# A change to a kernel

A Trainium2 kernel in Tile for eight cores. Each change is traced through the code before it is run; then its result is given, and at the end why.

## The inputs

From the reference program:

~~~python
D_MODEL = 2048
BATCH = 1
SEQ = 256
DEPTH = 1
CTX_LEN = 256
GRID_W = 64
N_DELTA_HEADS = 8
HEAD_DIM = 128
D_DELTA = N_DELTA_HEADS * HEAD_DIM
D_CONV = D_MODEL - D_DELTA
SHORT_CONV_W = 5
CONFORMER_CONV_W = 31
CHUNK = 64
D_FF = -(-(8 * D_MODEL) // (3 * 256)) * 256
EPS = 1e-6
V_END = 3 * D_DELTA
STATE_END = V_END + 4 * N_DELTA_HEADS
Z_END = STATE_END + D_DELTA
D_IN = Z_END + 2 * D_CONV
kernel_name = "hybrid_deltanet_conformer_dit_layer"
_drawn_inputs = setup_float32
def setup_float32(seed: int = 0) -> dict:
    key = jax.random.key(0)
    ks = jax.random.split(key, 24)
    f32 = jnp.float32
    nrm = lambda k, shape, s: jax.random.normal(k, shape, f32) * s
    gain = lambda k, shape: 1.0 + 0.02 * jax.random.normal(k, shape, f32)
    dt = jnp.exp(jax.random.uniform(ks[10], (DEPTH, 2, N_DELTA_HEADS), f32, math.log(1e-3), math.log(1e-1)))
    return {
        "x": nrm(ks[0], (BATCH, SEQ, D_MODEL), 1.0),
        "c": nrm(ks[1], (BATCH, D_MODEL), 1.0),
        "ctx": nrm(ks[2], (BATCH, CTX_LEN, D_MODEL), 1.0),
        "c_ctx": nrm(ks[3], (D_MODEL,), 1.0),
        "w_mod": nrm(ks[4], (DEPTH, D_MODEL, 6 * D_MODEL), 0.5 * D_MODEL ** -0.5),
        "b_mod": nrm(ks[5], (DEPTH, 6 * D_MODEL), 0.02),
        "mix_norm_pre": gain(ks[6], (DEPTH, D_MODEL)),
        "mix_norm_post": gain(ks[7], (DEPTH, D_MODEL)),
        "w_in": nrm(ks[8], (DEPTH, D_MODEL, D_IN), D_MODEL ** -0.5),
        "qkv_conv": nrm(ks[9], (DEPTH, SHORT_CONV_W, 3 * D_DELTA), SHORT_CONV_W ** -0.5),
        "a_log": jnp.log(jax.random.uniform(ks[11], (DEPTH, 2, N_DELTA_HEADS), f32, 1.0, 16.0)),
        "dt_bias": dt + jnp.log(-jnp.expm1(-dt)),
        "delta_out_norm": gain(ks[12], (DEPTH, HEAD_DIM)),
        "conf_dw": nrm(ks[13], (DEPTH, CONFORMER_CONV_W, D_CONV), CONFORMER_CONV_W ** -0.5),
        "conf_ln_w": gain(ks[14], (DEPTH, D_CONV)),
        "conf_ln_b": nrm(ks[15], (DEPTH, D_CONV), 0.02),
        "w_out": nrm(ks[16], (DEPTH, D_MODEL, D_MODEL), D_MODEL ** -0.5),
        "ffn_norm_pre": gain(ks[17], (DEPTH, D_MODEL)),
        "ffn_norm_post": gain(ks[18], (DEPTH, D_MODEL)),
        "w_gate": nrm(ks[19], (DEPTH, D_MODEL, D_FF), D_MODEL ** -0.5),
        "w_up": nrm(ks[20], (DEPTH, D_MODEL, D_FF), D_MODEL ** -0.5),
        "w_down": nrm(ks[21], (DEPTH, D_FF, D_MODEL), D_FF ** -0.5),
    }
def setup_float32(seed=0):
    import zlib
    import numpy as np
    out = dict(_drawn_inputs(seed))
    spreads = {}
    factors = {'c_ctx': 3.967,
     'mix_norm_pre': 6.905,
     'mix_norm_post': 8.0,
     'delta_out_norm': 22.418,
     'conf_ln_w': 64.0,
     'conf_ln_b': 64.0,
     'ffn_norm_pre': 20.721,
     'ffn_norm_post': 33.372}
    for name, (base, spread) in spreads.items():
        noise = np.random.default_rng([zlib.crc32(name.encode()), seed]).standard_normal(out[name].shape)
        drawn = base * np.exp(spread * noise) if base else spread * noise
        out[name] = jnp.asarray(drawn.astype(out[name].dtype))
    for name, factor in factors.items():
        out[name] = (out[name] * factor).astype(out[name].dtype)
    return out
def setup_inputs():
    return {k: jnp.asarray(v).astype(jnp.bfloat16) for k, v in setup_float32(0).items()}
~~~

## The kernel

This version passes the check below. Parts that the changes do not touch are left out, as marked.

~~~python
import numpy as np
import ml_dtypes
from concourse import mybir, bass
BF = mybir.dt.bfloat16
F32 = mybir.dt.float32
ACT = mybir.ActivationFunctionType
ALU = mybir.AluOpType
G8 = [list(range(8))]
ALL = ("core_a", "core_b", "hbm")
KT = 16
LEVELS = [2, 4, 8, 16, 32, 64]
def input_shard_spec():
    return {
        "a_log": (None, None, ALL),
        "dt_bias": (None, None, ALL),
        "conf_dw": (None, None, ALL),
        "conf_ln_w": (None, ALL),
        "conf_ln_b": (None, ALL),
        "w_gate": (None, None, ALL),
        "w_up": (None, None, ALL),
        "w_down": (None, ALL, None),
    }
def _consts():
    i = np.arange(128)
    r, c = i[:, None], i[None, :]
    ident = np.eye(128)
    neg_f = np.where(c > r, -30000.0, 0.0)
    neg_b = np.where(c < r, -30000.0, 0.0)
    same = (r // 2) == (c // 2)
    m1_f = np.where(same & (r > c), -1.0, 0.0)
    m1_b = np.where(same & (r < c), -1.0, 0.0)
    cols = [ident, neg_f, neg_b, m1_f, m1_b, r <= c, r >= c, r > c, r < c]
    for s in LEVELS:
        rb, cb = r // s, c // s
# ... lines 35 to 39 left out
    cb16 = np.concatenate(cols, axis=1).astype(ml_dtypes.bfloat16)
    sel = np.broadcast_to(np.eye(8, dtype=np.float32)[:, None, :], (8, 128, 8)).copy()
    return cb16, sel
def kernel(tc, ins, outs):
    nc = tc.nc
    V, S, T, GP, SY = nc.vector, nc.scalar, nc.tensor, nc.gpsimd, nc.sync
# ... lines 46 to 50 left out
    with contextlib.ExitStack() as es:
# ... lines 52 to 60 left out
        def ps(shape, dt=F32, name="ps"):
            return ppool.tile(shape, dt, tag="ps", name=name)
        def pi(shape, dt=F32, name="pi"):
            return ipool.tile(shape, dt, tag="pi", name=name)
        rr = [0]
        def pany(shape, dt=F32):
            rr[0] += 1
            return (ps, pi, pf, ps, pi, pf, ps, pi)[rr[0] % 8](shape, dt)
        def pf(shape, dt=F32, name="pf"):
            return fpool.tile(shape, dt, tag="pf", name=name)
        def one(shape, dt=F32, name=None):
            return spool.tile(shape, dt, name=name)
        def tmp(shape, dt=F32, name=None):
            return tpool.tile(shape, dt, tag="f2k", name=name)
        def ex(shape, name):
            return xpool.tile(shape, BF, tag="ex", name=name)
        def exh(shape, name):
            return xpool.tile(shape, BF, tag="exh", bufs=4, name=name)
        def big(shape, name):
            return apool.tile(shape, BF, tag="a", name=name)
        ET = mybir.EngineType
# ... lines 82 to 92 left out
        def vload(eng, n):
            t, r = (v1, n) if n < 3 else (v1b, n - 3)
            eng.dma_start(out=t[r * 16 : r * 16 + 16, :], in_=vrows[n].rearrange("(k p) -> k p", p=128))
        cb = cpool.tile([128, cb16.shape[1]], BF, name="cb")
# ... lines 97 to 101 left out
        S.dma_start(out=cb[:, 0:128], in_=cb_d[:, 0:128])
        vload(S, 2)
        pid = SY.partition_id()
        for j in range(1, 4):
            src = xf if j < 2 else cf
            SY.dma_start(out=xall[:, j, :], in_=src[0, (j % 2) * 128 : (j % 2) * 128 + 128, :])
        w_in = ins["w_in"]
        wba = one([128, KT, 32], BF, "wba")
        wm = ins["w_mod"]
        def wmod_load(t, i, sec, parts=1):
            kk = KT // parts
            for q in range(parts):
                SY.dma_start(
                    out=t[:, q * kk : q * kk + kk, i * 256 : i * 256 + 256],
                    in_=wm[0, q * kk * 128 : (q + 1) * kk * 128, bass.ds(pid * 256 + sec * 2048, 256)].rearrange(
                        "(k p) c -> p k c", p=128
                    ),
                )
        pig = GP.partition_id()
        v2 = one([58, 128], BF, "v2")
        bmod = ins["b_mod"][0, :].rearrange("(s d) -> s d", s=6)
        for b in range(2):
            GP.dma_start(out=v2[b * 6 : b * 6 + 6, :], in_=bmod[:, bass.ds(pig * 256 + b * 128, 128)])
        for n in range(3):
            GP.dma_start(out=v2[12 + n * 5 : 17 + n * 5, :], in_=ins["qkv_conv"][0, :, bass.ds(pig * 128 + n * 1024, 128)])
        GP.dma_start(out=v2[27:58, :], in_=ins["conf_dw"][0, :, :])
        wm1 = big([128, KT, 512], "wm1")
        hrow = one([1, 4], BF, "hrow")
# ... lines 130 to 133 left out
        def win_load(name, off, gate=None):
            t = wpool.tile([128, KT, 128], BF, tag="w", name=name)
            if gate is not None:
                V.tensor_copy(t[:, 0, 0:1], gate)
            SY.dma_start(out=t[:], in_=w_in[0, :, bass.ds(pid * 128 + off, 128)].rearrange("(k p) c -> p k c", p=128))
            return t
        ident = cb[:, 0:128]
        negf, negb = cb[:, 128:256], cb[:, 256:384]
        m1 = [cb[:, 384:512], cb[:, 512:640]]
        LEb, GEb, GTb, LTb = [cb[:, 640 + i * 128 : 768 + i * 128] for i in range(4)]
        mhalf = cpool.tile([128, 4], F32, name="mhalf")
        V.memset(mhalf[:], -0.5)
        eps6 = cpool.tile([128, 2], F32, name="eps6")
        V.memset(eps6[:, 0:1], 1e-6)
        V.memset(eps6[:, 1:2], 1.28e-10)
        ones_b = cpool.tile([128, 128], BF, name="ones_b")
        V.memset(ones_b[:], 1.0)
        o128 = cpool.tile([128, 128], BF, name="o128")
        o2048 = cpool.tile([128, 128], BF, name="o2048")
        o13 = cpool.tile([128, 128], BF, name="o13")
# ... lines 154 to 158 left out
        qpad = one([128, 1, 260], BF, "qpad")
        upad = one([128, 4, 94], BF, "upad")
        for t in (kpad, vpad, qpad, upad):
            V.memset(t[:], 0.0)
        Yb = [[one([128, 4, 128], BF, f"Yb{l}{d}") for d in range(2)] for l in range(3)]
# ... lines 164 to 166 left out
        p1 = ps([128, 32], BF)
        T.transpose(p1[:], v1[0:32, :], ident[0:32, 0:32])
        V.tensor_copy(vec[:, 0:32], p1[:])
        cth = one([128, 32], F32, "cth")
        S.activation(cth[:], vec[:, 0:32], ACT.Tanh, scale=0.5)
        csb = one([128, KT, 2], BF, "csb")
        V.tensor_scalar(vec[:, 0:32], vec[:, 0:32], 0.5, None, op0=ALU.mult)
# ... lines 174 to 183 left out
        rsx = one([128, 4], F32, "rsx")
        junkt = exh([128, 2, 1024], "junkt")
        xnT = big([128, KT, 512], "xnT")
        def x_stat(j):
            S.activation(junkt[:, 0], xall[:, j, 0:1024], ACT.Square, scale=2048.0**-0.5, accum_out=ssx[:, 0, j : j + 1])
            V.scalar_tensor_tensor(
                junkt[:, 1],
                xall[:, j, 1024:],
                1.0 / 2048,
                xall[:, j, 1024:],
                op0=ALU.mult,
                op1=ALU.mult,
                accum_out=ssx[:, 1, j : j + 1],
            )
        def x_comb(j):
            js = slice(j, j + 1)
            V.scalar_tensor_tensor(rsx[:, js], ssx[:, 0, js], 1e-6, ssx[:, 1, js], op0=ALU.add, op1=ALU.add)
            GP.tensor_tensor(rsx[:, js], rsx[:, js], mhalf[:, 0:1], op=ALU.pow)
        def x_scale(j):
            V.tensor_scalar(xall[:, j, :], xall[:, j, :], rsx[:, j : j + 1], None, op0=ALU.mult)
        pts = {}
        def x_trp(j):
            for kk in range(4):
                pt = (ps, pi, ps, pi)[kk]([128, 4, 128], BF)
                for i in range(4):
                    k = kk * 4 + i
                    T.transpose(pt[:, i, :], xall[:, j, k * 128 : k * 128 + 128], ident)
                pts[j, kk] = pt
        def x_ev(j):
            for kk in range(4):
                dst = xnT[:, kk * 4 : kk * 4 + 4, j * 128 : j * 128 + 128]
                if kk % 2 == 0:
                    S.copy(dst, pts[j, kk][:])
                else:
                    V.tensor_copy(dst, pts[j, kk][:])
        x_stat(0)
        V.tensor_copy(wm1[:, 0, 0:1], csb[:, 0, 0:1])
        wmod_load(wm1, 0, 0, 2)
        wmod_load(wm1, 1, 1, 2)
        SY.dma_start(out=wba[:], in_=w_in[0, :, 3072:3104].rearrange("(k p) c -> p k c", p=128))
        wk = wpool.tile([128, KT, 128], BF, tag="w", name="wk")
        def wk_load(h):
            SY.dma_start(
                out=wk[:, h * 8 : h * 8 + 8, :],
                in_=w_in[0, h * 1024 : h * 1024 + 1024, bass.ds(pid * 128 + 1024, 128)].rearrange("(k p) c -> p k c", p=128),
            )
        wk_load(0)
        x_comb(0)
        x_stat(1)
        x_scale(0)
        x_comb(1)
        x_stat(2)
        x_trp(0)
        x_scale(1)
        x_comb(2)
        x_ev(0)
        x_trp(1)
        x_stat(3)
        x_scale(2)
        x_comb(3)
        x_ev(1)
        x_trp(2)
        p2 = pf([128, 58], BF)
        T.transpose(p2[:], v2[:], ident[0:58, 0:58])
        vec2 = one([128, 58], F32, "vec2")
        V.tensor_copy(vec2[:], p2[:])
        bmt = one([128, 12], F32, "bmt")
        V.tensor_copy(bmt[:].rearrange("p (s b) -> p s b", b=2), vec2[:, 0:12].rearrange("p (b s) -> p s b", b=2))
        bm = bmt[:]
        hv = one([128, 18], F32, "hv")
        V.tensor_scalar(hv[:, 0:15], vec2[:, 12:27], 0.5, None, op0=ALU.mult)
        x_scale(3)
        x_ev(2)
        pm = pf([128, 4, 2])
        for i in range(4):
            for k in range(KT):
                T.matmul(
                    pm[:, i, :],
                    lhsT=wm1[:, k, i * 128 : i * 128 + 128],
                    rhs=csb[:, k, :],
                    start=(k == 0),
                    stop=(k == KT - 1),
                )
        dg = one([128, 15, 128], BF, "dg")
        def diag_g(i):
            V.tensor_scalar(dg[:, i, :], ident, hv[:, i : i + 1], None, op0=ALU.mult)
        for i in (5, 6, 7, 8):
            diag_g(i)
        ml1 = one([128, 8], F32, "ml1")
        V.tensor_tensor(
            ml1[:].rearrange("p (a b) -> p a b", b=2),
            pm[:],
            bm[:, 0:4].unsqueeze(2).to_broadcast([128, 4, 2]),
            op=ALU.add,
        )
        x_trp(3)
        x_ev(3)
        dwv = one([128, 31], F32, "dwv")
        V.tensor_copy(dwv[:], vec2[:, 27:58])
        for l in range(3):
            for d in range(2):
                GP.memset(Yb[l][d][:], 0.0)
        p1 = ps([128, 16], BF)
        T.transpose(p1[:], v1[32:48, :], ident[32:48, 32:48])
        V.tensor_copy(vec[:, 32:48], p1[:])
        mpre = vec[:, 32:48]
        p3 = pi([128, 4])
        T.matmul(p3[:], lhsT=ones_b[0:1, :], rhs=hrow[:], start=True, stop=True)
        hb = one([128, 4], F32, "hb")
        V.tensor_copy(hb[:], p3[:])
        ea = one([128, 2], F32, "ea")
        S.activation(ea[:], hb[:, 0:2], ACT.Exp)
        pw_ = ps([128, 512])
        for i in range(5):
            T.matmul(pw_[:], lhsT=ident, rhs=xnT[:, i, :], start=True, stop=True)
        mg1 = one([128, 8, 4, 2], F32, "mg1")
        def allgather(dst, src, pat="R p f -> S p R f"):
            with tc.collective(replica_groups=G8, shared_outs=[dst], sems=1) as cc:
                (r,) = cc.sems
                inc = cc.remote_dma_broadcast_einops(dst, src, remote_sem=r, repeat=pat)
                cc.wait_inc(r, inc, acquire=[dst])
        emt.__exit__(None, None, None)
        allgather(mg1[:].rearrange("p r a b -> p r (a b)"), ml1[:])
        V.tensor_copy(wk[:, 8, 0:1], ml1[:, 0:1])
        wk_load(1)
        wg = win_load("wgt", 3104 + 2048, ml1[:, 0:1])
        SY.dma_start(out=cb[:, 128:], in_=cb_d[:, 128:])
        for n in range(3, 6):
            vload(SY, n)
        for n, key in enumerate(("conf_ln_w", "conf_ln_b", "delta_out_norm")):
            SY.dma_start(out=v1b[48 + n : 49 + n, :], in_=ins[key][0:1, :])
        wa = win_load("wa", 3104 + 1024)
        wv = win_load("wv", 2048)
        wq = win_load("wq", 0)
        wz = win_load("wz", 3104)
        emt = tc.manual_schedule(engines={ET.DVE, ET.Activation})
        emt.__enter__()
        dc = ex([128, 31, 128], "dct")
        def diag_c(i):
            GP.tensor_scalar(dc[:, i, :], ident, dwv[:, i : i + 1], None, op0=ALU.mult)
        for i in (9, 10, 11):
            diag_g(i)
        sA = one([128, 2, 16], F32, "sA")
        for w in range(2):
            V.scalar_tensor_tensor(
                sA[:, w, :].rearrange("p (r b) -> p r b", b=2),
                mg1[:, :, 2:4, w],
                1.0,
                mpre.rearrange("p (r b) -> p r b", b=2),
                op0=ALU.add,
                op1=ALU.mult,
            )
        hT = big([128, KT, 512], "hT")
        pk = pf([128, 512])
        pba = [ps([128, 32]) for _ in range(4)]
        for k in range(KT):
            for w in range(2):
                sl = slice(w * 256, w * 256 + 256)
                a, b = sA[:, w, k : k + 1], mg1[:, k // 2, k % 2, w : w + 1]
                if w == 0 or k % 3 == 0:
                    V.tensor_scalar(hT[:, k, sl], xnT[:, k, sl], a, b, op0=ALU.mult, op1=ALU.add)
                else:
                    S.activation(hT[:, k, sl], xnT[:, k, sl], ACT.Identity, bias=b, scale=a)
            for j in range(4):
                T.matmul(
                    pba[j][:], lhsT=hT[:, k, j * 128 : j * 128 + 128], rhs=wba[:, k, :], start=(k == 0), stop=(k == KT - 1)
                )
            T.matmul(pk[:], lhsT=wk[:, k, :], rhs=hT[:, k, :], start=(k == 0), stop=(k == KT - 1))
        for i in (12, 13, 14, 0, 1, 2, 3, 4):
            diag_g(i)
        emt.__exit__(None, None, None)
        def proj(w, n, m=128):
            p = pf([m, n])
            for k in range(KT):
                T.matmul(p[:], lhsT=w[:, k, :], rhs=hT[:, k, 0:n], start=(k == 0), stop=(k == KT - 1))
            return p
        def conv(p, pad, n, dgi, pool):
            nb = n // 256
            S.copy(pad[:, :, 2:258], p[:].rearrange("p (b t) -> p b t", b=nb))
            pc = pool([128, n])
            for t in range(5):
                T.matmul(
                    pc[:].rearrange("p (b t) -> p b t", b=nb),
                    lhsT=dg[:, dgi * 5 + t, :],
                    rhs=pad[:, :, t : t + 256],
                    start=(t == 0),
                    stop=(t == 4),
                )
            return pc
        def silu2(pc, n, name):
            th = tmp([128, n], F32, name + "th")
            S.activation(th[:], pc, ACT.Tanh)
            r = one([128, n], BF, name + "T2")
            V.scalar_tensor_tensor(r[:], th[:], 1.0, pc, op0=ALU.add, op1=ALU.mult)
            return r
        for i in range(31):
            diag_c(i)
        with tc.manual_schedule(engines={ET.Activation}):
            bam = one([128, 4, 4, 8], F32, "bam")
            for j in range(4):
                V.tensor_tensor(
                    bam[:, j],
                    pba[j][:].rearrange("p (y h) -> p y h", h=8),
                    selt[:].unsqueeze(1).to_broadcast([128, 4, 8]),
                    op=ALU.mult,
                )
            S.copy(kpad[:, :, 2:258], pk[:].rearrange("p (b t) -> p b t", b=2))
            bas = one([128, 4, 4], F32, "bas")
            V.tensor_reduce(
                bas[:].rearrange("p j y -> p (j y)"),
                bam[:].rearrange("p j y h -> p (j y) h"),
                axis=mybir.AxisListType.X,
                op=ALU.add,
            )
            gx = one([128, 4, 4], F32, "gx")
            V.tensor_scalar(gx[:, 0:2], bas[:, :, 0:2].rearrange("p j d -> p d j"), -1.0, None, op0=ALU.mult)
            V.tensor_tensor(
                gx[:, 2:4],
                bas[:, :, 2:4].rearrange("p j d -> p d j"),
                hb[:, 2:4].unsqueeze(2).to_broadcast([128, 2, 4]),
                op=ALU.add,
            )
            gab = one([128, 4, 4], F32, "gab")
            V.scalar_tensor_tensor(gab[:], gx[:], -1.0, gx[:], op0=ALU.mult, op1=ALU.min)
            ge1 = one([128, 4, 4], F32, "ge1")
            S.activation(ge1[:], gab[:], ACT.Exp)
            gl = one([128, 4, 4], F32, "gl")
            S.activation(gl[:], ge1[:], ACT.Ln, bias=1.0)
            S.preload_act_table_set("exp_and_others")
            gsp = one([128, 4, 4], F32, "gsp")
            V.scalar_tensor_tensor(gsp[:], gx[:], 0.0, gl[:], op0=ALU.max, op1=ALU.add)
            g = one([128, 2, 4], F32, "g")
            V.scalar_tensor_tensor(
                g[:], gsp[:, 2:4], -1.0, ea[:].unsqueeze(2).to_broadcast([128, 2, 4]), op0=ALU.mult, op1=ALU.mult
            )
            lb = one([128, 2, 4], F32, "lb")
            V.tensor_scalar(lb[:], gsp[:, 0:2], -1.0, None, op0=ALU.mult)
            beta = one([128, 2, 4], F32, "beta")
            S.activation(beta[:], gsp[:, 0:2], ACT.Exp, scale=-1.0)
            STRb = [GTb, LTb]
            TRIb = [LEb, GEb]
            ghl = one([128, 2, 2, 4], BF, "ghl")
            V.tensor_copy(ghl[:, 0], g[:])
            V.tensor_tensor(ghl[:, 1], g[:], ghl[:, 0], op=ALU.subtract)
            gt = []
            for d in range(2):
                gtd = one([128, 2, 4, 128], BF, f"gt{d}")
                for x in range(2):
                    V.tensor_tensor(
                        gtd[:, x],
                        STRb[d].unsqueeze(1).to_broadcast([128, 4, 128]),
                        ghl[:, x, d, :].unsqueeze(2).to_broadcast([128, 4, 128]),
                        op=ALU.mult,
                    )
                gt.append(gtd)
            pkc = ps([128, 512])
            for t in range(5):
                T.matmul(
                    pkc[:].rearrange("p (b t) -> p b t", b=2),
                    lhsT=dg[:, 5 + t, :],
                    rhs=kpad[:, :, t : t + 256],
                    start=(t == 0),
                    stop=(t == 4),
                )
            kT2 = silu2(pkc[:], 512, "k")
            pgt = proj(wg, 256)
            thg = tmp([128, 256], F32, "thg")
            S.activation(thg[:], pgt[:], ACT.Tanh, scale=0.5)
            bdec, bdm = [], []
            for d in range(2):
                pd = pi([128, 4, 128])
                for x in range(2):
                    T.matmul(pd[:], lhsT=TRIb[d], rhs=gt[d][:, x], start=(x == 0), stop=(x == 1))
                bd = tmp([128, 4, 128], BF, f"bd{d}")
                for j in range(4):
                    S.activation(bd[:, j, :], pd[:, j, :], ACT.Exp, bias=lb[:, d, j : j + 1])
                bdec.append(bd)
            pa = proj(wa, 256)
            V.scalar_tensor_tensor(
                upad[:, :, 15:79],
                thg[:].rearrange("p (r t) -> p r t", r=4),
                1.0,
                pa[:].rearrange("p (r t) -> p r t", r=4),
                op0=ALU.add,
                op1=ALU.mult,
            )
            ksq = tmp([128, 512], BF, "ksq")
            V.tensor_tensor(ksq[:], kT2[:], kT2[:], op=ALU.mult)
            pkt = ps([128, 4, 128], BF)
            pss = ps([128, 4])
            for j in range(4):
                T.matmul(
                    pss[:, j : j + 1], lhsT=ksq[:, j * 128 : j * 128 + 128], rhs=ones_b[:, 0:1], start=True, stop=True
                )
            for j in range(4):
                T.transpose(pkt[:, j, :], kT2[:, j * 128 : j * 128 + 128], ident)
            kr = one([128, 4], F32, "kr")
            V.tensor_scalar(kr[:], pss[:], 1e-6, None, op0=ALU.add)
            GP.tensor_tensor(kr[:], kr[:], mhalf[:], op=ALU.pow)
            for d in range(2):
                bm_ = tmp([128, 4, 128], BF, f"bm{d}")
                V.tensor_tensor(bm_[:], bdec[d][:], m1[d].unsqueeze(1).to_broadcast([128, 4, 128]), op=ALU.mult)
                bdm.append(bm_)
            ktok = one([128, 4, 128], BF, "ktok")
            V.tensor_tensor(ktok[:], pkt[:], kr[:].unsqueeze(2).to_broadcast([128, 4, 128]), op=ALU.mult)
            pkn = ps([128, 4, 128], BF)
            for j in range(4):
                T.transpose(pkn[:, j, :], ktok[:, j, :], ident)
            knT = one([128, 512], BF, "knT")
            S.copy(knT[:], pkn[:].rearrange("p j t -> p (j t)"))
        pg = ps([128, 2, 3, 4])
        for d in range(2):
            for n, w in enumerate((TRIb[d], STRb[d], ones_b[:])):
                for x in range(2):
                    T.matmul(pg[:, d, n, :], lhsT=w, rhs=ghl[:, x, d, :], start=(x == 0), stop=(x == 1))
        eg = one([128, 2, 3, 4], F32, "eg")
        S.activation(eg[:], pg[:], ACT.Exp)
        be = one([128, 2, 4], F32, "be")
        V.tensor_tensor(be[:], beta[:], eg[:, :, 0, :], op=ALU.mult)
        pG = ps([128, 4, 128])
        for j in range(4):
            sl = slice(j * 128, j * 128 + 128)
            T.matmul(pG[:, j, :], lhsT=knT[:, sl], rhs=knT[:, sl], start=True, stop=True)
        M, Yms = [], []
        for d in range(2):
            Ym = tmp([128, 4, 128], BF, f"Ym{d}")
            V.tensor_tensor(Ym[:], pG[:], bdm[d][:], op=ALU.mult)
            Yms.append(Ym)
            Md = one([128, 4, 128], BF, f"M{d}")
            V.tensor_tensor(Md[:], pG[:], bdec[d][:], op=ALU.mult)
            M.append(Md)
        pv = proj(wv, 512)
        p1 = ps([128, 52], BF)
        T.transpose(p1[:, 0:51], v1b[:], ident[0:51, 0:51])
        V.tensor_copy(vec[:, 48:96], p1[:, 0:48])
        V.tensor_scalar(hv[:, 15:18], p1[:, 48:51], 0.5, None, op0=ALU.mult)
        mpost, fpre, fpost = [vec[:, 48 + 16 * i : 64 + 16 * i] for i in range(3)]
        pu = pf([128, 256])
        for t in range(31):
            T.matmul(
                pu[:].rearrange("p (r t) -> p r t", r=4),
                lhsT=dc[:, t, :],
                rhs=upad[:, :, t : t + 64],
                start=(t == 0),
                stop=(t == 30),
            )
        ub = tmp([128, 256], BF, "ub")
        S.copy(ub[:], pu[:])
        usq = tmp([128, 256], BF, "usq")
        S.activation(usq[:], pu[:], ACT.Square)
        pst = pf([128, 2, 2])
        for j in range(2):
            sl = slice(j * 128, j * 128 + 128)
            T.matmul(pst[:, j, 0:1], lhsT=ub[:, sl], rhs=ones_b[:, 0:1], start=True, stop=True)
            T.matmul(pst[:, j, 1:2], lhsT=usq[:, sl], rhs=ones_b[:, 0:1], start=True, stop=True)
        stl = one([128, 4], F32, "stl")
        V.tensor_scalar(stl[:], pst[:].rearrange("p a b -> p (a b)"), 1.0 / 1024, None, op0=ALU.mult)
        stg = one([128, 8, 4], F32, "stg")
        allgather(stg[:], stl[:])
        ib4 = ident.unsqueeze(1).to_broadcast([128, 4, 128])
        R, Tm = [], []
        def hc(ap, s, par):
            return ap.rearrange("p (b two s) -> p b two s", two=2, s=s)[:, :, par, :]
        def hc4(ap, s, par):
            return ap.rearrange("p j (b two s) -> p j b two s", two=2, s=s)[:, :, :, par, :]
        def pk4(ap, s):
            return ap.rearrange("p j (b s) -> p j b s", s=s)
        with tc.high_priority():
            for d in range(2):
                Ym = Yms[d]
                pr = ps([128, 4, 128])
                T.matmul(pr[:], lhsT=ident, rhs=ib4, start=True, stop=False)
                for j in range(4):
                    T.matmul(pr[:, j, :], lhsT=Ym[:, j, :], rhs=ident, start=False, stop=(j == 3))
                Rd = one([128, 4, 128], BF, f"R{d}")
                Td = one([128, 4, 128], BF, f"T{d}")
                S.copy(Rd[:], pr[:])
                V.tensor_tensor(Td[:], Ym[:], ib4, op=ALU.add)
                R.append(Rd)
                Tm.append(Td)
            for l, s in enumerate(LEVELS):
                nb = 64 // s
                last = s == 64
                with tc.manual_schedule(engines={ET.PE, ET.DVE, ET.Activation}):
                    for d in range(2):
                        par = 1 - d
                        mk = cb[:, 1152 + (2 * l + d) * 64 : 1152 + (2 * l + d) * 64 + 64]
                        py = pi([128, 4, 64])
                        for j in range(4):
                            T.matmul(
                                py[:, j, :].rearrange("p (b s) -> p b s", s=s),
                                lhsT=M[d][:, j, :],
                                rhs=hc(R[d][:, j, :], s, par),
                                start=True,
                                stop=True,
                            )
                        V.tensor_tensor(
                            hc4(Yb[l % 3][d][:], s, par),
                            pk4(py[:], s),
                            mk.rearrange("p (b s) -> p b s", s=s).unsqueeze(1).to_broadcast([128, 4, nb, s]),
                            op=ALU.mult,
                        )
                    for d in range(2):
                        par = 1 - d
                        Y = Yb[l % 3][d]
                        pR = ps([128, 4, 64])
                        add = d == 1 and not last
                        for j in range(4):
                            o = pR[:, j, :].rearrange("p (b s) -> p b s", s=s)
                            T.matmul(o, lhsT=Tm[d][:, j, :], rhs=hc(Y[:, j, :], s, par), start=True, stop=not add)
                            if add:
                                T.matmul(o, lhsT=Tm[d][:, j, :], rhs=hc(ident, s, par), start=False, stop=True)
                        if last:
                            lo = d * 64
                            S.copy(hc4(R[d][lo : lo + 64], s, par), pk4(pR[lo : lo + 64], s))
                        elif add:
                            S.copy(hc4(R[d][:], s, par), pk4(pR[:], s))
                        else:
                            V.tensor_tensor(hc4(R[d][:], s, par), hc4(R[d][:], s, par), pk4(pR[:], s), op=ALU.add)
                    if not last:
                        for d in range(2):
                            par = 1 - d
                            Y = Yb[l % 3][d]
                            pT = ps([128, 4, 64])
                            for j in range(4):
                                o = pT[:, j, :].rearrange("p (b s) -> p b s", s=s)
                                T.matmul(o, lhsT=Y[:, j, :], rhs=hc(Tm[d][:, j, :], s, 1 - par), start=True, stop=d == 0)
                                if d == 1:
                                    T.matmul(o, lhsT=ident, rhs=hc(Tm[d][:, j, :], s, 1 - par), start=False, stop=True)
                            td = hc4(Tm[d][:], s, 1 - par)
                            if d == 0:
                                V.tensor_tensor(td, td, pk4(pT[:], s), op=ALU.add)
                            else:
                                S.copy(td, pk4(pT[:], s))
                            if l < 3:
                                GP.memset(Y[:], 0.0)
        S.copy(vpad[:, :, 2:258], pv[:].rearrange("p (b t) -> p b t", b=2))
        pvc = pf([128, 4, 128])
        for j in range(4):
            for t in range(5):
                T.matmul(
                    pvc[:, j, :],
                    lhsT=vpad[:, j // 2, (j % 2) * 128 + t : (j % 2) * 128 + t + 128],
                    rhs=dg[:, 10 + t, :],
                    start=(t == 0),
# ... lines 629 to 637 left out
        ):
            for d in range(2):
                a = one([128, 4, 128], BF, f"{nm}{d}")
                (V if nm == "vb" else GP).tensor_tensor(a[:], src, sc[:, d, :].unsqueeze(2).to_broadcast([128, 4, 128]), op=ALU.mult)
                lst.append(a)
        NEGT = [negb, negf]
        A, qd = [], []
        wo = [wpool.tile([128, 2048], BF, tag="w", name=f"wo{i}") for i in range(2)]
        for i in range(2):
            SY.dma_start(out=wo[i][:], in_=ins["w_out"][0, bass.ds(pid * 128 + i * 1024, 128), :])
        xown = wpool.tile([32, 2048], BF, tag="w", name="xown")
# ... lines 649 to 660 left out
        def f_q():
            pq = pf([128, 256])
            for k in range(KT):
                T.matmul(pq[:], lhsT=wq[:, k, :], rhs=hT[:, k, 0:256], start=(k == 0), stop=(k == KT - 1))
                yield 0.13
            S.copy(qpad[:, :, 2:258], pq[:].rearrange("p (b t) -> p b t", b=1))
        def f_qconv():
            pqc = ps([128, 256])
# ... lines 669 to 678 left out
            made["q"] = qT2
            S.activation(qsq[:], qT2[:], ACT.Square, scale=1.024)
        def f_dec(d):
            pdp = pf([128, 2, 2, 128])
            for j in range(2):
                for x in range(2):
                    T.matmul(pdp[:, 0, j, :], lhsT=gt[d][:, x, j, :], rhs=TRIb[d], start=(x == 0), stop=False)
                    yield 0.067
                T.matmul(pdp[:, 0, j, :], lhsT=ident, rhs=NEGT[d], start=False, stop=True)
                yield 0.067
                for x in range(2):
# ... lines 690 to 700 left out
        def f_kq():
            qT2 = made["q"]
            for d in range(2):
                a = one([128, 2, 128], BF, f"qd{d}")
                GP.tensor_tensor(a[:], qT2[:].rearrange("p (j t) -> p j t", j=2), A[d][:, 1], op=ALU.mult)
                qd.append(a)
            pkq = ps([128, 2, 128])
# ... lines 708 to 713 left out
        def f_ln():
            pln = pf([128, 2, 256])
            for q in range(2):
                for j in range(2):
                    for x in range(2):
                        T.matmul(
                            pln[:, q, j * 128 : j * 128 + 128],
                            lhsT=lhl[:, x, q, j : j + 1].to_broadcast([128, 128]),
                            rhs=ident,
                            start=(x == 0),
                            stop=(x == 1),
                        )
                        yield 0.067
            ln1 = tmp([128, 256], F32, "ln1")
            V.tensor_tensor(ln1[:], ub[:], pln[:, 0, :], op=ALU.mult)
            V.tensor_tensor(ln1[:], ln1[:], pln[:, 1, :], op=ALU.add)
            V.tensor_scalar(ln1[:], ln1[:], hv[:, 15:16], hv[:, 16:17], op0=ALU.mult, op1=ALU.add)
# ... lines 731 to 733 left out
        def f_z():
            pz = pf([128, 256])
            for k in range(KT):
                T.matmul(pz[:], lhsT=wz[:, k, :], rhs=hT[:, k, 0:256], start=(k == 0), stop=(k == KT - 1))
                yield 0.13
            zth = tmp([128, 256], F32, "zth")
            acts.append(S.activation(zth[:], pz[:], ACT.Tanh, scale=0.5))
            V.scalar_tensor_tensor(zs[:], zth[:], 1.0, pz[:], op0=ALU.add, op1=ALU.mult)
            with tc.issue_after(acts[0].ins), tc.issue_after(acts[1].ins):
                S.preload_act_table_set("natural_log_exp_and_others")
# ... lines 744 to 756 left out
        def chain_():
            yield from f_q()
            yield from f_dec(0)
            yield from f_qconv()
            yield from f_dec(1)
            yield from f_ln()
            yield from f_kq()
            yield from f_z()
            yield from f_mod()
        work = chain_()
        def fill(t):
            while t > 0:
                c = next(work, None)
                if c is None:
                    return
                t -= c
        def warm(n, rhs=None):
            rhs = cb[:, 0:512] if rhs is None else rhs
            w_ = pany(list(rhs.shape))
            for i in range(n):
                T.matmul(w_[:], lhsT=ident, rhs=rhs, start=True, stop=True)
        def c1(dst, b, i, start, stop):
            T.matmul(dst, lhsT=wo[i][:, b * 128 : b * 128 + 128], rhs=mix[:, i, :], start=start, stop=stop)
        with tc.high_priority(), tc.manual_schedule(engines={ET.PE, ET.Pool}):
            s4 = one([128, 4, 4], F32, "s4")
            GP.tensor_tensor(s4[:], stg[:, 0:4], stg[:, 4:8], op=ALU.add)
            GP.tensor_tensor(s4[:, 0:2], s4[:, 0:2], s4[:, 2:4], op=ALU.add)
            sts = one([128, 2, 2], F32, "sts")
            stv = sts[:].rearrange("p a b -> p (a b)")
            GP.tensor_tensor(stv, s4[:, 0], s4[:, 1], op=ALU.add)
            mu2 = one([128, 2], F32, "mu2")
            GP.tensor_tensor(mu2[:], sts[:, :, 0], sts[:, :, 0], op=ALU.mult)
            var = one([128, 2], F32, "var")
            GP.tensor_tensor(var[:], sts[:, :, 1], mu2[:], op=ALU.subtract)
            lnr = one([128, 2, 2], F32, "lnr")
            GP.tensor_scalar(var[:], var[:], 0.0, 4e-6, op0=ALU.max, op1=ALU.add)
            GP.tensor_tensor(lnr[:, 0, :], var[:], mhalf[:, 0:2], op=ALU.pow)
            GP.tensor_tensor(lnr[:, 1, :], sts[:, :, 0], lnr[:, 0, :], op=ALU.mult)
            GP.tensor_scalar(lnr[:, 1, :], lnr[:, 1, :], -1.0, None, op0=ALU.mult)
            lhl = one([128, 2, 2, 2], BF, "lhl")
            GP.tensor_copy(lhl[:, 0], lnr[:])
            GP.tensor_tensor(lhl[:, 1], lnr[:], lhl[:, 0], op=ALU.subtract)
            nW = []
            for d in range(2):
# ... lines 801 to 810 left out
            for step in range(4):
                vns = []
                for d in range(2):
# ... lines 814 to 818 left out
                    vn = one([128, 128], BF, f"vn{d}{step}")
                    (S.copy if step == 0 else V.tensor_copy)(vn[:], pvn[:])
                    vns.append(vn)
                    if step >= 2:
                        pos_in.append((step == 2, d, j, Sst[d], vn))
                    fill(0.45 if step == 0 else 0.15)
                for d in range(2):
                    if step == 3:
# ... lines 827 to 831 left out
                    if step == 0:
                        V.tensor_copy(ns[:], pS[:])
                    else:
                        V.scalar_tensor_tensor(
                            ns[:], Sst[d][:], eg[:, d, 2, j : j + 1], pS[:], op0=ALU.mult, op1=ALU.add
# ... lines 837 to 846 left out
            for j in range(2):
                S.activation(osq[:, j * 128 : j * 128 + 128], po[j][:], ACT.Square)
            fill(1.7)
            pos = pi([128, 256])
# ... lines 851 to 853 left out
            S.activation(ors[:], pos[:], ACT.Ln, bias=eps6[:, 1:2])
            S.activation(ors[:], ors[:], ACT.Exp, scale=-0.5)
            V.scalar_tensor_tensor(ors[:], ors[:], hv[:, 17:18], zs[:], op0=ALU.mult, op1=ALU.mult)
            fill(99)
# ... lines 858 to 868 left out
        def v16(ap):
            return ap.rearrange("p (r b) -> p r b", b=2)
# ... lines 871 to 888 left out
        def gu_load(want):
            for grp, c0, key, lo, hi in gu_parts:
                if grp != want:
                    continue
                for h in range(2):
                    SY.dma_start(
                        out=gu[grp][h][:, :, c0 : c0 + hi - lo],
                        in_=ins[key][0, h * 1024 : h * 1024 + 1024, lo:hi].rearrange("(k p) c -> p k c", p=128),
                    )
        gu_load(0)
        def gu_rest(sent):
            for h in range(2):
                V.tensor_copy(gu[1][h][:, 0, 0:1], sent)
            gu_load(1)
        def exchange2(dsts, srcs, **pat):
            with tc.collective(replica_groups=G8, shared_outs=dsts, sems=2) as cc:
                incs = [
                    cc.remote_dma_broadcast_einops(dst, src, remote_sem=r, **pat)
                    for dst, src, r in zip(dsts, srcs, cc.sems)
                ]
                for dst, inc, r in zip(dsts, incs, cc.sems):
                    cc.wait_inc(r, inc, acquire=[dst])
        def reduce_blocks(contract, name, nwarm, then=None, pre=None):
            snd = [exh([128, 8, 256], f"{name}s{h}") for h in range(2)]
            for h in range(2):
                for b2 in range(4):
                    started = pre is not None and h == 0
                    p = pre[b2] if started else pany([128, 2, 256])
                    for i in range(2):
                        contract(p[:, i, :], h * 8 + b2 * 2 + i, started)
                    dst = snd[h][:].rearrange("p s (b t) -> p b s t", t=32)[:, b2 * 2 : b2 * 2 + 2]
                    src = p[:].rearrange("p b (s t) -> p b s t", t=32)
                    S.copy(dst[:, 0], src[:, 0])
                    V.tensor_copy(dst[:, 1], src[:, 1])
            if then is not None:
# ... lines 924 to 927 left out
            for h in range(2):
                if h == 1:
                    warm(nwarm)
                for r in range(8):
                    T.matmul(
                        res[:, h * 8 : h * 8 + 8, :],
                        lhsT=ident,
                        rhs=rcv[h][:, r, :].rearrange("p (b t) -> p b t", t=32),
                        start=(r == 0),
# ... lines 937 to 939 left out
        def rstd(src, eps, name, nwarm=0):
            sq = tmp([128, 16, 32], BF, name + "q")
            for h in range(2):
                S.activation(sq[:, h * 8 : h * 8 + 8], src[:, h * 8 : h * 8 + 8], ACT.Square)
            p = ps([128, 32])
            for b in range(16):
# ... lines 946 to 949 left out
            S.activation(r[:], p[:], ACT.Ln, bias=eps6[:, 0:1])
            ie = S.activation(r[:], r[:], ACT.Exp, scale=-0.5)
            return r, ie
        def chan(ap):
            return ap.unsqueeze(2).to_broadcast([128, 16, 32])
        def tok(ap):
            return ap.unsqueeze(1).to_broadcast([128, 16, 32])
        xo = one([128, 16, 32], F32, "xo")
        def own_tokens():
            pxo = pany([128, 16, 32], BF)
            for k in range(KT):
                T.transpose(pxo[:, k, :], xown[:, k * 128 : k * 128 + 128], ident[0:32, 0:32])
            V.tensor_copy(xo[:], pxo[:])
        def c1b(dst, b, started):
            if not started:
                c1(dst, b, 1, True, False)
            c1(dst, b, 0, False, not started or b % 2 == 1)
        def after_out(sent):
            gu_rest(sent)
            own_tokens()
# ... lines 970 to 989 left out
        FB = [(192, 128, 0), (320, 128, 0), (448, 128, 0), (576, 128, 0), (0, 128, 0), (128, 128, 0)]
        wd = []
        wd45 = big([128, 2, 2048], "wd45")
        for i, (c0, n, po_) in enumerate(FB):
            t = wd45[:, i - 4] if i >= 4 else wpool.tile([128, 2048], BF, tag="w", name=f"wd{i}")
# ... lines 995 to 999 left out
        actT = one([128, 6, 256], BF, "actT")
        GP.memset(actT[0:64, 0, :], 0.0)
        def mm8(dst, grp, c0, h):
            for k in range(8):
                T.matmul(
                    dst,
                    lhsT=gu[grp][h][:, k, c0 : c0 + 128],
                    rhs=hfv[h][:, k],
                    start=(h == 0 and k == 0),
                    stop=(h == 1 and k == 7),
                )
        FBC = [(1, 0, 0, 384), (1, 128, 0, 512), (1, 256, 0, 640), (0, 0, 1, 384), (0, 128, 1, 512)]
# ... lines 1012 to 1014 left out
        with tc.manual_schedule(engines={ET.PE}):
# ... lines 1016 to 1021 left out
            for i, (gg, gc, ug, uc) in enumerate(FBC):
                if i == 0:
                    pgg, puu = first[0][:], first[1][:]
                else:
                    pgu = pany([128, 2, 256])
                    for h in range(2):
# ... lines 1028 to 1034 left out
        def c2(dst, b, started):
            for i, (t, n, o) in enumerate(wd):
                T.matmul(
                    dst,
                    lhsT=t[o : o + n, b * 128 : b * 128 + 128],
                    rhs=actT[o : o + n, i, :],
                    start=(i == 0),
                    stop=(i == 5),
                )
# ... lines 1044 to 1060 left out
        for h in range(2):
            pfn = pany([128, 2, 128], BF)
            for q in range(2):
                T.transpose(pfn[:, q, :], x2[:, h * 2 + q].rearrange("p b t -> p (b t)"), ident)
            S.copy(fin[h][:], pfn[:].rearrange("p q c -> p (q c)"))
        exchange2([t[:] for t in fall], [t[:] for t in fin], repeat="R p f -> S p R f")
        ov = out[0].rearrange("(r t) (b h f) -> h b t r f", t=32, h=2, f=256)
        for h in range(2):
            for b in range(4):
                eng = SY if b % 2 == 0 else S
                eng.dma_start(out=ov[h, b], in_=fall[h][b * 32 : b * 32 + 32])
~~~

## The check

Each version is built for the chip and then run in the instruction-level simulator with its race detector on. The run must end, and the outputs must be finite and agree with the reference within bounds. A version can fail by a data race, a semaphore race, a deadlock, NaN or inf, wrong values, a read of memory that it has not written, or a refusal by the build. The simulator fills memory that was never written with NaN and refuses most reads of bytes that still belong to an earlier tile. Tile gives a tile its slot at its first write; tiles of one tag take their slots in the order in which the code first writes them, while other ready work may be reordered; a deadlock over slots is found when the kernel is built.

## Change 1, to the kernel above

~~~diff
--- before.py
+++ after.py
@@ -276,10 +276,10 @@
             bm[:, 0:4].unsqueeze(2).to_broadcast([128, 4, 2]),
             op=ALU.add,
         )
+        dwv = one([128, 31], F32, "dwv")
+        V.tensor_copy(dwv[:], vec2[:, 27:58])
         x_trp(3)
         x_ev(3)
-        dwv = one([128, 31], F32, "dwv")
-        V.tensor_copy(dwv[:], vec2[:, 27:58])
         for l in range(3):
             for d in range(2):
                 GP.memset(Yb[l][d][:], 0.0)
@@ -294,7 +294,7 @@
         ea = one([128, 2], F32, "ea")
         S.activation(ea[:], hb[:, 0:2], ACT.Exp)
         pw_ = ps([128, 512])
-        for i in range(5):
+        for i in range(2):
             T.matmul(pw_[:], lhsT=ident, rhs=xnT[:, i, :], start=True, stop=True)
         mg1 = one([128, 8, 4, 2], F32, "mg1")
         def allgather(dst, src, pat="R p f -> S p R f"):
@@ -319,8 +319,11 @@
         emt = tc.manual_schedule(engines={ET.DVE, ET.Activation})
         emt.__enter__()
         dc = ex([128, 31, 128], "dct")
+        NPE = 21
         def diag_c(i):
             GP.tensor_scalar(dc[:, i, :], ident, dwv[:, i : i + 1], None, op0=ALU.mult)
+        for i in range(6):
+            S.activation(dc[:, i, :], ident, ACT.Identity, scale=dwv[:, i : i + 1])
         for i in (9, 10, 11):
             diag_g(i)
         sA = one([128, 2, 16], F32, "sA")
@@ -376,7 +379,7 @@
             r = one([128, n], BF, name + "T2")
             V.scalar_tensor_tensor(r[:], th[:], 1.0, pc, op0=ALU.add, op1=ALU.mult)
             return r
-        for i in range(31):
+        for i in range(6, NPE):
             diag_c(i)
         with tc.manual_schedule(engines={ET.Activation}):
             bam = one([128, 4, 4, 8], F32, "bam")
@@ -429,7 +432,7 @@
             for d in range(2):
                 gtd = one([128, 2, 4, 128], BF, f"gt{d}")
                 for x in range(2):
-                    V.tensor_tensor(
+                    (GP if d else V).tensor_tensor(
                         gtd[:, x],
                         STRb[d].unsqueeze(1).to_broadcast([128, 4, 128]),
                         ghl[:, x, d, :].unsqueeze(2).to_broadcast([128, 4, 128]),
@@ -519,18 +522,26 @@
         V.tensor_scalar(hv[:, 15:18], p1[:, 48:51], 0.5, None, op0=ALU.mult)
         mpost, fpre, fpost = [vec[:, 48 + 16 * i : 64 + 16 * i] for i in range(3)]
         pu = pf([128, 256])
-        for t in range(31):
+        acc = one([128, 256], F32, "acc")
+        acc4 = acc[:].rearrange("p (r t) -> p r t", r=4)
+        for t in range(NPE, 31):
+            w_ = dwv[:, t : t + 1]
+            if t == NPE:
+                GP.tensor_scalar(acc4, upad[:, :, t : t + 64], w_, None, op0=ALU.mult)
+            else:
+                GP.scalar_tensor_tensor(acc4, upad[:, :, t : t + 64], w_, acc4, op0=ALU.mult, op1=ALU.add)
+        for t in range(NPE):
             T.matmul(
                 pu[:].rearrange("p (r t) -> p r t", r=4),
                 lhsT=dc[:, t, :],
                 rhs=upad[:, :, t : t + 64],
                 start=(t == 0),
-                stop=(t == 30),
+                stop=(t == NPE - 1),
             )
         ub = tmp([128, 256], BF, "ub")
-        S.copy(ub[:], pu[:])
+        V.tensor_tensor(ub[:], pu[:], acc[:], op=ALU.add)
         usq = tmp([128, 256], BF, "usq")
-        S.activation(usq[:], pu[:], ACT.Square)
+        S.activation(usq[:], ub[:], ACT.Square)
         pst = pf([128, 2, 2])
         for j in range(2):
             sl = slice(j * 128, j * 128 + 128)
~~~

### Trace

1. Hunks in diff order.
 - `dwv` and its copy move above `x_trp(3)`; [128,31] F32, DVE.
 - The `pw_` loop goes from 5 matmuls to 2; one `ps` bank.
 - `NPE = 21`; six ScalarE Identity activations write `dc[:, 0..5, :]` (tag `ex`).
 - `diag_c` now runs over 6..20.
 - `gt1` is written by GpSimd instead of VectorE.
 - New `acc` [128,256] F32: ten GpSimd operations over taps 21..30.
 - The `pu` loop runs over taps 0..20 and stops at 20.
 - `ub` becomes a VectorE add of `pu` and `acc`; `usq` squares `ub`.

2. Moved `dwv`. Does its source exist yet? `V.tensor_copy(vec2[:], p2[:])` stands well above, after `x_trp(2)`, and writes all 58 columns; 27:58 gives 31. The copy and its producer are both on DVE, and Tile emits the dependency wait. Its neighbours are the `ml1` add and the evacuations of `x_ev(3)`, neither of which touches `dwv`.

3. `pw_`. Each matmul is `start=True, stop=True` into the same [128,512] F32 tile, 2048 bytes, one bank. `xnT[:, 0, :]` and `xnT[:, 1, :]` are complete in all four token blocks after `x_ev(3)`. No printed line reads `pw_`, so fewer writes change only timing. The tag's sequence of first writes still contains it.

4. `dc` indices.
 - ScalarE writes i = 0, 1, ..., 5; GpSimd writes 6, 7, ..., 20. Together that is 0..20 with no gap.
 - The matmuls read `dc[:, t, :]` for t = 0, 10, 20, all written. Blocks 21..30 stay unwritten; is there a reader? The only printed reader is `for t in range(NPE)`, so none.
 - Accumulation: t=0 has `start`, t=20 has `stop=(t == NPE - 1)`, closing the group.

5. Legality of the activation. `ident` is bf16 SBUF, output bf16 SBUF, and the scale is a [128,1] F32 pointer, the form that `S.activation(hT..., scale=a)` also takes. The Trainium skill's ScalarE page gives `func(scale*in+bias)` with per-partition operands. With no bias this yields diag(w), rounded to bf16, as `diag_c` does.

6. Can these six, placed in a manual ScalarE order, wait on something behind them? They need `dwv` (DVE, traced before this manual block opens), `ident` (loaded at the start), and a slot of `ex`. The `ex` tag's pool size is in left-out lines. What the printed lines show is that the allocation order is unchanged: `dct` was first written by GpSimd after this block and is now first written inside it. If an `ex` slot were held by an x buffer, its last printed users would be `x_trp(3)` and its kin, traced earlier. None of the later hT activations feeds the six, so no cycle appears.

7. `gt1` on GpSimd. Inputs are `STRb[1]` = `LTb`, a slice of `cb` in SBUF, and `ghl[:, x, 1, :]`, SBUF bf16; output is SBUF. No PSUM operand, so the PSUM ban does not apply. Who writes `cb[:, 128:]`? `SY.dma_start(out=cb[:, 128:], ...)`, traced before. `ghl` is written by two VectorE operations just above; Tile places the cross-engine wait. Readers `T.matmul(pd[:], ..., rhs=gt[d][:, x])` and `f_dec` (partly left out) come after. On the Pool queue it stands behind the 15 `diag_c`, which need only `dwv` and `ident`; nothing there depends on `gt1`.

8. `acc`, first trip t=21: `acc4 = upad[:, :, 21:85] * w21`; shape [128,4,64], all 256 columns written. Middle trip t=25: window 25:89, in place `acc4*1 + upad*w25`. Last t=30: window 30:94, exactly the tile's 94 columns. Thus the first read of `acc` follows a full write. `upad` was zeroed with `V.memset` and filled at 15:79 by the `pa` operation, traced earlier.

9. Are ten in-place GpSimd operations ordered? The GPSIMD page says consecutive Pool instructions are no barrier between cores, but core k owns its own 16 partitions, and every operand here starts at partition 0 with dim 0 unchanged. No core reads another core's partitions, and Tile tracks the read-after-write besides. The in-place access has the same pattern for input and output.

10. Is `GP.scalar_tensor_tensor` an allowed instruction? Operands are SBUF only: bf16 `upad`, F32 pointer, F32 `acc`, mult and add. Printed code uses that call only on VectorE; on GpSimd it uses `tensor_tensor` and `tensor_scalar`. The Trainium skill does not say whether the Pool engine takes it. This stays an open risk, leaning legal because the operands break no stated memory rule.

11. `ub`. `V.tensor_tensor(ub[:], pu[:], acc[:])` has one PSUM input and one SBUF input; the Trainium skill's PSUM page limits VectorE to at most one tensor input from PSUM, which holds. Output is bf16 in SBUF. Layout: `pu` is viewed as r,t with 256 = 4×64, and `acc` likewise, so columns agree.

12. Values. Sum of taps 0..20 plus 21..30 is the full 31-tap convolution. Taps on GpSimd use F32 weights rather than bf16-rounded diagonals, which does not worsen rounding. `usq` squares the rounded `ub`; the mean was already formed from the rounded `ub`, so the variance is self-consistent and shifts only at bf16 rounding level. The floor `max(var,0)+4e-6` remains.

13. Slots and cycles. `pu` keeps its place among the `pf` tiles: `pv`, `pu`, `pst`. Its release now waits on the VectorE add, hence on `acc`, hence on `upad`, `dwv` and the Pool queue. Could Pool be stuck behind `s4`, which needs `stg`, which needs `ub`? `s4` depends on the gather that depends on `acc`, so it cannot be scheduled ahead of `acc` while ready work is selected. The level loop uses `pi` and `ps` only, so the new VectorE add does not feed back into it.

14. Space and names. `acc` adds 1024 bytes per partition in `spool`; the total cannot be formed from the printed lines. No printed tile is called `acc`. The new loop variable `w_` is separate from the local `w_` of `warm`.

15. Weighing. The riskiest new access is the in-place `acc4` chain read by `ub`; the `t == NPE` branch writes all 256 columns first, and Tile orders the rest. The remaining doubt is refusal of the Pool three-operand instruction or a lack of space, neither shown by a line. The forecast is a pass.

Verdict before the run: it passes the check (chance of passing: 77 in 100).

### Result

The version was refused by the build.

~~~text
ValueError: I-787: Engine Pool is invalid for TensorScalarPtr instruction. Must be DVE. A scalar_tensor_tensor runs only on the Vector engine (DVE), and the compiler refuses the program. Use nc.vector.scalar_tensor_tensor
~~~

## Trying a fix

The build refuses `scalar_tensor_tensor` on Pool: it becomes a TensorScalarPtr instruction, and the message demands DVE for it. Change 1 emits it at `GP.scalar_tensor_tensor(acc4, ...)`, first at t = 22, nine times up to t = 30. Step 10 left this as an open risk and leaned the wrong way, from the memory rules. The t = 21 line is `GP.tensor_scalar` with a pointer, the form of `diag_c`, and stays. No other printed line calls `scalar_tensor_tensor` on GP. The nine multiply-adds need an engine that takes them. VectorE keeps taps 21 to 30 off TensorE and needs no new tile; a product tile and separate adds on Pool would take more SBUF, whose total is not printed.

~~~diff
--- before.py
+++ after.py
@@ -530,5 +530,5 @@
                 GP.tensor_scalar(acc4, upad[:, :, t : t + 64], w_, None, op0=ALU.mult)
             else:
-                GP.scalar_tensor_tensor(acc4, upad[:, :, t : t + 64], w_, acc4, op0=ALU.mult, op1=ALU.add)
+                V.scalar_tensor_tensor(acc4, upad[:, :, t : t + 64], w_, acc4, op0=ALU.mult, op1=ALU.add)
         for t in range(NPE):
             T.matmul(
~~~

All nine refused instructions move to VectorE with the same SBUF operands, so the values stay. Tile orders the Pool write of tap 21 before them and `ub` after them. No tile is added by the patch. What remains is what the early refusal may have hidden: the 1024 bytes of `acc`, the `ex` slot now taken inside the manual ScalarE order, and `gt1` on Pool. The printed lines show no fault in these. Chance of passing: 84 in 100.

The patched version was refused by the build.

~~~text
ValueError: Not enough space for pool "spool" with 61.46875 kb per partition, max_allocated=0 in MemoryType.SB. There was 61.28125 kb per partition left
Pool allocated at kernel.py:60
~~~

### A second try, on top of the first

The first fault is gone: no Pool refusal is reported, and a fault it hid now shows. `spool` asks for 61.46875 kb per partition and 61.28125 are left, 0.1875 kb too much. `one` takes a private place in `spool` for each name. The only name that change 1 adds is `acc`, 256 columns of 4 bytes, 1 kb; without it the pool asks for 60.46875 kb, which fits. Step 14 left this total open. `acc` lives only from tap 21 to the add into `ub`, so it needs no private place. `tmp` has slots, tag `f2k`, that already hold [128, 512] F32, 2 kb, so `acc` adds nothing there. A bf16 `acc` would also fit but would round each partial sum.

~~~diff
--- before.py
+++ after.py
@@ -523,5 +523,5 @@
         mpost, fpre, fpost = [vec[:, 48 + 16 * i : 64 + 16 * i] for i in range(3)]
         pu = pf([128, 256])
-        acc = one([128, 256], F32, "acc")
+        acc = tmp([128, 256], F32, "acc")
         acc4 = acc[:].rearrange("p (r t) -> p r t", r=4)
         for t in range(NPE, 31):
~~~

`spool` returns to 60.46875 kb, under 61.28125. The new risk is a wait over `f2k` slots: `acc` is first written after `Ym1` and before `ub`. While `Ym0` is written, `bd0`, `bd1`, `bm0` and `bm1` are live, so the tag has at least five slots. Beside `acc` only `Ym0` and `Ym1`, then `ub`, need stay, and no earlier tile's release depends on `acc`. A further hidden fault remains possible. Chance of passing: 85 in 100.

The patched version passed the check.

The run confirms both repairs together, though not on a chip: the nine multiply-adds build on VectorE, and `acc` fits in an `f2k` slot. It cures the faults. Given up is Pool's share of taps 22 to 30; only tap 21 stays there. The first try says a product tile "would take more SBUF"; taken through `tmp` it need not. That at least five slots exist is inferred, as the pool's line is left out.

## Why change 1 failed

The first message itself gives the deciding rule: `scalar_tensor_tensor` runs only on the Vector engine. Before the change, every printed call of it went through `V`, and Pool had only forms that it takes.

The second fault falls under the rule for pools: each name taken through `one` holds its own bytes in `spool`, and their total must fit in what is left of a partition. Without `acc` it did.

On a chip. The build refuses this version, so no program exists and nothing reaches a chip.

The trace in hindsight. Step 10 reached the right line, then left it "leaning legal because the operands break no stated memory rule". Memory rules do not settle whether an engine has an instruction. The step itself noted that printed code makes this call only on VectorE; that contrast was a warning, though knowing the engine rule is what decides it.

Step 9 counts "ten in-place GpSimd operations"; only nine are in place, since t=21 writes `acc4` from `upad` alone. Step 14 rightly said that the total could not be formed from the printed lines, but step 15 gave the doubt little weight. The bytes were avoidable: `acc` has a short life and could have shared a rotating tag from the start.

Step 13's claim that `s4` stays behind `acc` on Pool was not tested as traced, because there the whole chain was to go to Pool, and that version was never built. In the patched version, which passed, only the first tap does.

To carry over. When a change issues `scalar_tensor_tensor` through `nc.gpsimd`, expect the build to refuse it: the message allows it on DVE only. For any operation moved or added to Pool, check that the engine takes that instruction, apart from whether its operands are in SBUF. A refusal can hide another, so also ask where each new tile gets its bytes. A short-lived one can share a tag, provided that its slot comes free without waiting on the tile itself.
